# A change to a kernel

A Trainium2 kernel in Tile for eight cores. Each change is traced through the code before it is run; then its result is given, and at the end why.

## The reference

~~~python
import math
import jax, jax.numpy as jnp
from jax import lax
import numpy as np
D_MODEL = 1024
BATCH = 1
SEQ = 1024
DEPTH = 1
HEAD_DIM = 64
N_Q_HEADS = 8
N_KV_HEADS = 2
Q_PER_KV = N_Q_HEADS // N_KV_HEADS
ATTN_WIDTH = N_Q_HEADS * HEAD_DIM
KV_WIDTH = N_KV_HEADS * HEAD_DIM
WINDOW = 128
BLOCK = 128
N_BUCKETS = 32
MAX_DISTANCE = 128
CONV_WIDTH = D_MODEL - ATTN_WIDTH
CONV_GROUPS = 8
CONV_K = 3
IN_PROJ_WIDTH = ATTN_WIDTH + 2 * KV_WIDTH + 3 * CONV_WIDTH
D_FF = -(-8 * D_MODEL // (3 * 256)) * 256
N_MOD = 6
EPS = 1e-6
NEG_INF = -1e30
kernel_name = "hymba_swa_sink_shortconv_adaln_block"
def rmsnorm(x, g):
    xf = x.astype(jnp.float32)
    y = xf * lax.rsqrt(jnp.mean(xf * xf, axis=-1, keepdims=True) + EPS)
    return (y * g.astype(jnp.float32)).astype(x.dtype)
def t5_bucket(dist):
    max_exact = N_BUCKETS // 2
    is_small = dist < max_exact
    d = jnp.maximum(dist, 1).astype(jnp.float32)
    large = max_exact + (jnp.log(d / max_exact) / math.log(MAX_DISTANCE / max_exact)
                         * (N_BUCKETS - max_exact)).astype(jnp.int32)
    large = jnp.minimum(large, N_BUCKETS - 1)
    return jnp.where(is_small, dist, large)
def banded_sink_attention(q, k, v, sinks, rel_bias):
    b, s = q.shape[0], q.shape[1]
    nb = s // BLOCK
    qb = q.reshape(b, nb, BLOCK, N_KV_HEADS, Q_PER_KV, HEAD_DIM)
    kb = k.reshape(b, nb, BLOCK, N_KV_HEADS, HEAD_DIM)
    vb = v.reshape(b, nb, BLOCK, N_KV_HEADS, HEAD_DIM)
    def with_prev(t):
        prev = jnp.concatenate([jnp.zeros_like(t[:, :1]), t[:, :-1]], axis=1)
        return jnp.concatenate([prev, t], axis=2)
    kw, vw = with_prev(kb), with_prev(vb)
    scores = jnp.einsum("bnqkgd,bnskd->bnkgqs", qb, kw).astype(jnp.float32) * (HEAD_DIM ** -0.5)
    qi = jnp.arange(BLOCK, dtype=jnp.int32)[:, None]
    sj = jnp.arange(2 * BLOCK, dtype=jnp.int32)[None, :]
    dist = qi + BLOCK - sj
    bias = rel_bias[t5_bucket(jnp.maximum(dist, 0))]
    bias = jnp.transpose(bias, (2, 0, 1)).reshape(N_KV_HEADS, Q_PER_KV, BLOCK, 2 * BLOCK)
    scores = scores + bias.astype(jnp.float32)
    in_window = (dist >= 0) & (dist < WINDOW)
    key_pos = jnp.arange(nb, dtype=jnp.int32)[:, None] * BLOCK - BLOCK + sj
    valid = in_window[None] & (key_pos >= 0)[:, None, :]
    scores = jnp.where(valid[None, :, None, None], scores, NEG_INF)
    sink = sinks.astype(jnp.float32).reshape(N_KV_HEADS, Q_PER_KV)[None, None, :, :, None, None]
    m = jnp.maximum(jnp.max(scores, axis=-1, keepdims=True), sink)
    p = jnp.exp(scores - m)
    p = p / (jnp.sum(p, axis=-1, keepdims=True) + jnp.exp(sink - m))
    out = jnp.einsum("bnkgqs,bnskd->bnqkgd", p.astype(v.dtype), vw)
    return out.reshape(b, s, ATTN_WIDTH)
def causal_short_conv(u, w):
    s = u.shape[1]
    up = jnp.pad(u, ((0, 0), (CONV_K - 1, 0), (0, 0)))
    return w[0] * up[:, 0:s] + w[1] * up[:, 1:s + 1] + w[2] * up[:, 2:s + 2]
def setup_float32(seed: int = 0) -> dict:
    key = jax.random.key(0)
    ks = jax.random.split(key, 20)
    f32 = jnp.float32
    n = lambda k, shape, scale: (jax.random.normal(k, shape, f32) * scale)
    return {
        "x": n(ks[0], (BATCH, SEQ, D_MODEL), 1.0),
        "c": n(ks[1], (BATCH, D_MODEL), 1.0),
        "rel_bias": n(ks[2], (N_BUCKETS, N_Q_HEADS), 0.5),
        "w_ada": n(ks[3], (DEPTH, D_MODEL, N_MOD * D_MODEL), D_MODEL ** -0.5),
        "b_ada": n(ks[4], (DEPTH, N_MOD * D_MODEL), 0.01),
        "g_norm1": 1.0 + n(ks[5], (DEPTH, D_MODEL), 0.02),
        "w_in": n(ks[6], (DEPTH, D_MODEL, IN_PROJ_WIDTH), D_MODEL ** -0.5),
        "sinks": n(ks[7], (DEPTH, N_Q_HEADS), 1.0),
        "conv_w": n(ks[8], (DEPTH, CONV_K, CONV_WIDTH), CONV_K ** -0.5),
        "g_attn_out": 1.0 + n(ks[9], (DEPTH, ATTN_WIDTH), 0.02),
        "g_conv_out": 1.0 + n(ks[10], (DEPTH, CONV_WIDTH), 0.02),
        "w_out": n(ks[11], (DEPTH, D_MODEL, D_MODEL), D_MODEL ** -0.5),
        "g_norm2": 1.0 + n(ks[12], (DEPTH, D_MODEL), 0.02),
        "w_gu": n(ks[13], (DEPTH, D_MODEL, 2 * D_FF), D_MODEL ** -0.5),
        "w_down": n(ks[14], (DEPTH, D_FF, D_MODEL), D_FF ** -0.5),
        "g_final": 1.0 + n(ks[15], (D_MODEL,), 0.02),
    }
def reference_float32(x, c, rel_bias, w_ada, b_ada, g_norm1, w_in, sinks, conv_w, g_attn_out,
              g_conv_out, w_out, g_norm2, w_gu, w_down, g_final):
    b, s = x.shape[0], x.shape[1]
    cond = jax.nn.silu(c)
    splits = [ATTN_WIDTH, ATTN_WIDTH + KV_WIDTH, ATTN_WIDTH + 2 * KV_WIDTH,
              ATTN_WIDTH + 2 * KV_WIDTH + CONV_WIDTH, ATTN_WIDTH + 2 * KV_WIDTH + 2 * CONV_WIDTH]
    for l in range(DEPTH):
        mod = (cond @ w_ada[l] + b_ada[l])[:, None, :]
        sh1, sc1, g1, sh2, sc2, g2 = jnp.split(mod, N_MOD, axis=-1)
        h = rmsnorm(x, g_norm1[l]) * (1.0 + sc1) + sh1
        proj = h @ w_in[l]
        q, k, v, gate_b, gate_c, xc = jnp.split(proj, splits, axis=-1)
        q = q.reshape(b, s, N_Q_HEADS, HEAD_DIM)
        k = k.reshape(b, s, N_KV_HEADS, HEAD_DIM)
        v = v.reshape(b, s, N_KV_HEADS, HEAD_DIM)
        attn = banded_sink_attention(q, k, v, sinks[l], rel_bias)
        conv = gate_b * causal_short_conv(gate_c * xc, conv_w[l])
        merged = jnp.concatenate([rmsnorm(attn, g_attn_out[l]), rmsnorm(conv, g_conv_out[l])], axis=-1)
        x = x + g1 * (merged @ w_out[l])
        h2 = rmsnorm(x, g_norm2[l]) * (1.0 + sc2) + sh2
        gate, up = jnp.split(h2 @ w_gu[l], 2, axis=-1)
        x = x + g2 * ((jax.nn.silu(gate) * up) @ w_down[l])
    return rmsnorm(x, g_final)
_drawn_inputs = setup_float32
def setup_float32(seed=0):
    import zlib
    import numpy as np
    out = dict(_drawn_inputs(seed))
    spreads = {}
    factors = {'b_ada': 3.245,
     'g_norm1': 3.761,
     'sinks': 29.827,
     'g_attn_out': 69.672,
     'g_conv_out': 68.246,
     'g_norm2': 14.32,
     'g_final': 21.585}
    for name, (base, spread) in spreads.items():
        noise = np.random.default_rng([zlib.crc32(name.encode()), seed]).standard_normal(out[name].shape)
        drawn = base * np.exp(spread * noise) if base else spread * noise
        out[name] = __import__('jax').numpy.asarray(drawn.astype(out[name].dtype))
    for name, factor in factors.items():
        out[name] = (out[name] * factor).astype(out[name].dtype)
    return out
def setup_inputs():
    return {k: jnp.asarray(v).astype(jnp.bfloat16) for k, v in setup_float32(0).items()}
def reference(**inputs):
    out = reference_float32(**{k: v.astype(jnp.float32) for k, v in inputs.items()})
    return jax.tree.map(lambda v: v.astype(jnp.bfloat16), out)
~~~

## The kernel

This version passes the check below.

~~~python
import numpy as np
import ml_dtypes
import concourse.bass as bass
from concourse import masks
from concourse import mybir
AF = mybir.ActivationFunctionType
ALU = mybir.AluOpType
AX = mybir.AxisListType
BF = mybir.dt.bfloat16
F32 = mybir.dt.float32
ALL8 = ("core_a", "core_b", "hbm")
HP = (0, 2, 1, 3)
GROUPS = [list(range(8))]
NEG = -1e30
EPS = 1e-6
F32R = mybir.dt.float32r
def input_shard_spec():
    return {
        "c": (None, ALL8),
        "w_ada": (None, ALL8, None),
        "w_down": (None, ALL8, None),
    }
def _bucket(d):
    import math
    if d < 16:
        return d
    v = 16 + int(np.float32(np.log(np.float32(d) / np.float32(16))) / np.float32(math.log(128 / 16)) * np.float32(16))
    return min(v, 31)
def _consts():
    bf = ml_dtypes.bfloat16
    ident = np.eye(128, dtype=np.float32)
    p = np.arange(128)
    bd = (p[:, None] // 8 == p[None, :] // 8).astype(np.float32)
    oh = np.zeros((33, 383), np.float32)
    for i in range(383):
        d = 255 - i
        if 0 <= d < 128:
            oh[_bucket(d), i] = 1.0
        else:
            oh[32, i] = NEG
    flags = np.zeros((8, 2), np.float32)
    for r in range(8):
        first = (r >> 1) == 0
        flags[r] = (NEG, 0.0) if first else (0.0, 1.0)
    cb = np.concatenate([bd, ident[::-1]], axis=1).astype(bf)
    return cb, oh.astype(bf), flags
def kernel(tc, ins, outs):
    nc = tc.nc
    out = outs[0]
    cb_np, oh_np, flags_np = _consts()
    cb_d = nc.inline_tensor(cb_np, name="k_consts")
    oh_d = nc.inline_tensor(oh_np, name="k_onehot")
    fl_d = nc.inline_tensor(flags_np, name="k_flags")
    ext_d = nc.dram_tensor("ext_bias", [4, 383], BF)
    from contextlib import ExitStack
    with ExitStack() as es:
        pool = es.enter_context(tc.sbuf_pool(name="main", bufs=1))
        work = es.enter_context(tc.sbuf_pool(name="work", bufs=2))
        mm = es.enter_context(tc.psum_pool(name="mm", bufs=8))
        def mmt(shape, dt=F32, nm="mm"):
            return mm.tile(shape, dt, name=nm, tag="mm")
        pid = nc.sync.partition_id()
        g = pid % 2
        t = pid // 2
        T = lambda shape, dt, nm: pool.tile(shape, dt, name=nm)
        es.enter_context(tc.manual_schedule())
        MODP = ((0, 16), (16, 32))
        mod_s = [T([128, n], F32, f"mod_s{i}") for i, (_, n) in enumerate(MODP)]
        mod_r = [T([128, 8, n], F32, f"mod_r{i}") for i, (_, n) in enumerate(MODP)]
        m_s = [T([128, 8, 4, 16], BF, f"m_s{i}") for i in range(2)]
        m_r = [T([128, 8, 4, 16], BF, f"m_r{i}") for i in range(2)]
        h_s = [T([128, 2, 8, 32], BF, f"h_s{i}") for i in range(2)]
        h_r = [T([128, 8, 8, 32], BF, f"h_r{i}") for i in range(4)]
        y_s = [T([128, 2, 1024], BF, f"y_s{i}") for i in range(2)]
        y_r = [T([128, 8, 2, 128], BF, f"y_r{i}") for i in range(3)] + [T([128, 8, 128], BF, f"y_r{i}") for i in (3, 4)]
        o_s = [T([128, 2, 128], BF, f"o_s{i}") for i in range(2)]
        o_r = [T([128, 2, 1024], BF, f"o_r{i}") for i in range(3)] + [T([128, 1024], BF, f"o_r{i}") for i in (3, 4)]
        shared = [z[:] for z in (*mod_r, *m_r, *h_r, *y_r, *o_r)]
        cc = es.enter_context(tc.collective(replica_groups=GROUPS, sems=25, shared_outs=shared))
        sems = list(cc.sems)
        def send(dst, src, **pat):
            s = sems.pop(0)
            inc = cc.remote_dma_broadcast_einops(dst, src, remote_sem=s, **pat)
            cc.wait_inc(s, inc, acquire=[dst])
        c_t = T([128, 1], BF, "c_t")
        wa = T([128, 6144], BF, "wa")
        wada = ins["w_ada"][0]
        oh = T([33, 383], BF, "oh")
        x = ins["x"][0]
        xin = T([128, 3, 1024], BF, "xin")
        halo = (t * 2 + 7) % 8
        sv = T([128, 128], BF, "sv")
        sv2 = T([128, 128], BF, "sv2")
        rb = T([33, 4], BF, "rb")
        ident = T([128, 128], BF, "ident")
        wsrc = T([128, 512], BF, "wsrc")
        mhalf = T([128, 2], F32, "mhalf")
        epst = T([128, 1], F32, "epst")
        ones = T([128, 128], BF, "ones")
        sk = T([128, 4], BF, "sk")
        fl = T([128, 2], F32, "fl")
        cb = T([128, 256], BF, "cb")
        bd = cb[:, 0:128]
        rev = cb[:, 128:256]
        nc.vector.memset(wsrc[:], 0.0)
        nc.vector.memset(rb[:], 1.0)
        nc.vector.memset(sv[:], 0.0)
        nc.vector.memset(sv2[:], 0.0)
        nc.vector.memset(mhalf[:], -0.5)
        nc.vector.memset(epst[:], EPS)
        nc.vector.memset(ones[:], 1.0)
        nc.scalar.dma_start(out=c_t[:], in_=ins["c"][:, :].rearrange("o (p f) -> (o p) f", f=1))
        nc.scalar.dma_start(out=wa[:, 0:1024], in_=wada[:, 0:1024])
        nc.scalar.dma_start(out=wa[:, 1024:2048], in_=wada[:, 1024:2048])
        nc.scalar.dma_start(out=oh[:], in_=oh_d[:, :])
        nc.scalar.preload_act_table_set("natural_log_exp_and_others")
        nc.sync.dma_start(out=rb[0:32, :], in_=ins["rel_bias"][:, bass.ds(g * 4, 4)])
        nc.sync.dma_start(out=xin[:, 2, :], in_=x[bass.ds(t * 256 + 128, 128), :])
        nc.sync.dma_start(out=xin[:, 1, :], in_=x[bass.ds(t * 256, 128), :])
        masks.make_identity(nc, ident[:])
        nc.gpsimd.dma_start(out=sv[0:48, :], in_=ins["b_ada"][0].rearrange("(r p) -> r p", p=128))
        nc.gpsimd.dma_start(out=sv[48:56, :], in_=ins["g_norm1"][0].rearrange("(r p) -> r p", p=128))
        pidp = nc.gpsimd.partition_id()
        gp_ = pidp % 2
        nc.gpsimd.dma_start(out=sv[56:62, :], in_=ins["conv_w"][0][:, bass.ds(gp_ * 256, 256)].rearrange("k (c p) -> k c p", p=128))
        nc.gpsimd.dma_start(out=sk[:], in_=ins["sinks"][:, bass.ds(gp_ * 4, 4)].broadcast_to([128, 4]))
        nc.gpsimd.dma_start(out=fl[:], in_=fl_d[bass.ds(pidp, 1), :].broadcast_to([128, 2]))
        def warm(n):
            ps = mmt([128, 512], nm="warm")
            for _ in range(n):
                nc.tensor.matmul(ps[:], lhsT=wsrc[:, 0:128], rhs=wsrc[:], start=True, stop=True)
        win = ins["w_in"][0].rearrange("(k p) f -> p k f", p=128)
        wgu = ins["w_gu"][0].rearrange("(k p) f -> p k f", p=128)
        wov = ins["w_out"][0].rearrange("(k p) f -> p k f", p=128)
        wq = T([128, 8, 256], BF, "wq")
        wkk = T([128, 8, 2, 64], BF, "wkk")
        wv = T([128, 8, 64], BF, "wv")
        wcv = T([128, 3, 8, 256], BF, "wcv")
        xo = T([128, 1024], BF, "xo")
        wo = T([128, 8, 1024], BF, "wo")
        wg = T([128, 8, 352], BF, "wg")
        wu = T([128, 8, 352], BF, "wu")
        wd = T([128, 3, 1024], BF, "wd")
        def gate(tile_ap):
            nc.gpsimd.memset(tile_ap, 0.0)
        def load1():
            gate(wq[0:1, 0, 0:1])
            nc.sync.dma_start(out=wq[:], in_=win[:, :, bass.ds(g * 256, 256)])
            nc.sync.dma_start(out=wkk[:, :, 0], in_=win[:, :, bass.ds(g * 64 + 512, 64)])
            nc.sync.dma_start(out=xin[:, 0, :], in_=x[bass.ds(halo * 128, 128), :])
            nc.sync.dma_start(out=cb[:], in_=cb_d[:, :])
            nc.sync.dma_start(out=bias[:], in_=bass.AP(ext_d, 0, [[1, 128], [383, 4], [1, 256]]))
            nc.sync.dma_start(out=wv[:], in_=win[:, :, bass.ds(g * 64 + 640, 64)])
            for s in (2, 1, 0):
                nc.sync.dma_start(out=wcv[:, s], in_=win[:, :, bass.ds(g * 256 + 768 + 512 * s, 256)])
            for nm_, r0, n_ in (("g_norm2", 0, 8), ("g_attn_out", 8, 4), ("g_conv_out", 12, 4)):
                nc.sync.dma_start(out=sv2[r0:r0 + n_, :], in_=ins[nm_][0].rearrange("(r p) -> r p", p=128))
            nc.sync.dma_start(out=sv2[16:24, :], in_=ins["g_final"].rearrange("(r p) -> r p", p=128))
            nc.sync.dma_start(out=wa[:, 2048:6144], in_=wada[:, 2048:6144])
            for i in range(2):
                nc.sync.dma_start(out=wo[:, 4 * i:4 * i + 4, 0:512], in_=wov[:, 4 * i:4 * i + 4, 0:512])
        def load3():
            gate(wo[0:1, 0, 512:513])
            nc.sync.dma_start(out=xo[:], in_=x.rearrange("(b r) f -> b r f", r=128)[:, bass.ds(pid * 16, 16), :])
            for i in range(2):
                nc.sync.dma_start(out=wo[:, 4 * i:4 * i + 4, 512:1024], in_=wov[:, 4 * i:4 * i + 4, 512:1024])
        def load4():
            gate(wg[0:1, 0, 0:1])
            nc.sync.dma_start(out=wg[:], in_=wgu[:, :, bass.ds(pid * 352, 352)])
            nc.sync.dma_start(out=wu[:], in_=wgu[:, :, bass.ds(pid * 352 + 2816, 352)])
        def load5():
            gate(wd[0:1, 0, 0:1])
            nc.sync.dma_start(out=wd[:, 0:2, :], in_=ins["w_down"][0][0:256, :].rearrange("(k p) f -> p k f", p=128))
            nc.sync.dma_start(out=wd[0:96, 2, :], in_=ins["w_down"][0][256:352, :])
        def rstd(o, ss, tmp, scale):
            nc.scalar.activation(tmp, ss, AF.Ln, scale=scale, bias=epst[:, 0:1])
            nc.scalar.activation(o, tmp, AF.Exp, scale=-0.5)
        ce = T([128, 1], F32, "ce")
        cond = T([128, 1], BF, "cond")
        nc.scalar.activation(ce[:], c_t[:], AF.Exp, scale=-1.0)
        nc.vector.tensor_scalar(ce[:], ce[:], 1.0, None, op0=ALU.add)
        nc.vector.reciprocal(ce[:], ce[:])
        nc.vector.tensor_tensor(cond[:], c_t[:], ce[:], op=ALU.mult)
        bias = T([128, 4, 256], BF, "bias")
        bias0 = T([128, 4, 256], BF, "bias0")
        ext = T([4, 383], BF, "ext")
        def mod_part(i):
            lo, n = MODP[i]
            ps = mmt([128, n], nm=f"modps{i}")
            for m in range(n):
                nc.tensor.matmul(ps[:, m:m + 1], lhsT=wa[:, (lo + m) * 128:(lo + m + 1) * 128], rhs=cond[:], start=True, stop=True)
            nc.vector.tensor_copy(mod_s[i][:], ps[:])
            send(mod_r[i][:], mod_s[i][:], repeat="R p f -> S p R f")
        mod = T([128, 48], F32, "mod")
        def mod_reduce(i):
            lo, n = MODP[i]
            nc.vector.tensor_reduce(mod[:, lo:lo + n], mod_r[i][:].rearrange("p r f -> p f r"), axis=AX.X, op=ALU.add)
            nc.vector.tensor_tensor(mod[:, lo:lo + n], mod[:, lo:lo + n], svt[:, lo:lo + n], op=ALU.add)
        warm(7)
        mod_part(0)
        extp = mmt([4, 383], nm="extp")
        nc.tensor.matmul(extp[:], lhsT=rb[:], rhs=oh[:], start=True, stop=True)
        nc.vector.tensor_copy(ext[:], extp[:])
        nc.sync.dma_start(out=ext_d[:, :].rearrange("(b a) f -> a b f", a=2), in_=ext[:])
        load1()
        warm(5)
        xss = T([128, 3], F32, "xss")
        xrs = T([128, 3], F32, "xrs")
        xrt = T([128, 3], F32, "xrt")
        h1 = T([128, 8, 384], BF, "h1")
        x12 = [mmt([128, 2, 256], nm=f"x12_{i}") for i in range(4)]
        def xnorm_a(b):
            if b == 1:
                nc.vector.scalar_tensor_tensor(work.tile([128, 1024], BF, name="jk1", tag="P")[:], xin[:, b], 1.0, xin[:, b], op0=ALU.mult, op1=ALU.mult, accum_out=xss[:, b:b + 1])
            else:
                nc.scalar.activation(work.tile([128, 1024], BF, name="jk0", tag="PT")[:], xin[:, b], AF.Square, accum_out=xss[:, b:b + 1])
            rstd(xrs[:, b:b + 1], xss[:, b:b + 1], xrt[:, b:b + 1], 1.0 / 1024)
        def xnorm_b(b):
            dh = work.tile([128, 128], BF, name="dh")
            dl = work.tile([128, 128], BF, name="dl")
            nc.vector.tensor_scalar(dh[:], ident[:], xrs[:, b:b + 1], None, op0=ALU.mult)
            nc.vector.scalar_tensor_tensor(dl[:], ident[:], xrs[:, b:b + 1], dh[:], op0=ALU.mult, op1=ALU.subtract)
            if b == 0:
                pts = [mmt([128, 4, 128], nm=f"xpt{i}") for i in range(2)]
                xT0.extend(pts)
            for k in range(8):
                o = xT0[k // 4][:, k % 4] if b == 0 else x12[k // 2][:, k % 2, (b - 1) * 128:b * 128]
                for i, d in enumerate((dh, dl)):
                    nc.tensor.matmul(o, lhsT=xin[:, b, k * 128:(k + 1) * 128], rhs=d[:], start=i == 0, stop=i == 1)
        xT0 = []
        xnorm_a(2)
        xnorm_a(1)
        xnorm_b(2)
        svp = mmt([128, 128], BF, "svp")
        nc.tensor.transpose(svp[:], sv[:], ident[:])
        svt = T([128, 62], F32, "svt")
        xnorm_b(1)
        nc.vector.tensor_copy(svt[:], svp[:, 0:62])
        mod_reduce(0)
        A1 = T([128, 8], F32, "A1")
        nc.vector.scalar_tensor_tensor(A1[:], mod[:, 8:16], 1.0, svt[:, 48:56], op0=ALU.add, op1=ALU.mult)
        def h1_evac(o, i, k):
            if k < 4:
                nc.scalar.activation(o, i, AF.Identity, scale=A1[:, k:k + 1], bias=mod[:, k:k + 1])
            else:
                nc.vector.tensor_scalar(o, i, A1[:, k:k + 1], mod[:, k:k + 1], op0=ALU.mult, op1=ALU.add)
        for k in (0, 4, 1, 5, 2, 6, 3, 7):
            h1_evac(h1[:, k, 128:384], x12[k // 2][:, k % 2], k)
        nc.gpsimd.tensor_copy(wkk[:, :, 1], wkk[:, :, 0])
        dgw = T([128, 6, 128], BF, "dgw")
        for k in range(6):
            nc.gpsimd.tensor_scalar(dgw[:, k], ident[:], svt[:, 56 + k:57 + k], None, op0=ALU.mult)
        qT = T([128, 2, 256], F32R, "qT")
        kT = T([128, 384], F32R, "kT")
        vv = T([128, 3, 64], BF, "vv")
        KO = (0, 4, 1, 5, 2, 6, 3, 7)
        qp = mmt([128, 2, 256], nm="qp")
        for c in range(2):
            for i, k in enumerate(KO):
                nc.tensor.matmul(qp[:, c], lhsT=wq[:, k, c * 128:(c + 1) * 128], rhs=h1[:, k, 128:384], start=i == 0, stop=i == 7)
            nc.scalar.activation(qT[:, c], qp[:, c], AF.Copy, scale=0.125)
        kp = mmt([128, 256], nm="kp")
        for k in range(8):
            nc.tensor.matmul(kp[:], lhsT=wkk[:, k].rearrange("p a b -> p (a b)"), rhs=h1[:, k, 128:384], start=k == 0, stop=k == 7)
        xnorm_a(0)
        nc.vector.tensor_copy(kT[:, 128:384], kp[:])
        skn = T([128, 4], F32, "skn")
        sk32 = T([128, 4], F32, "sk32")
        def halo_evac():
            for k in (0, 4, 1, 5, 2, 6, 3, 7):
                h1_evac(h1[:, k, 0:128], xT0[k // 4][:, k % 4], k)
        def halo_k():
            kq = mmt([128, 128], nm="kq")
            for k in range(8):
                nc.tensor.matmul(kq[:], lhsT=wkk[:, k].rearrange("p a b -> p (a b)"), rhs=h1[:, k, 0:128], start=k == 0, stop=k == 7)
            nc.vector.tensor_copy(kT[:, 0:128], kq[:])
            vq = mmt([128, 64], nm="vq")
            for k in range(8):
                nc.tensor.matmul(vq[:], lhsT=h1[:, k, 0:128], rhs=wv[:, k], start=k == 0, stop=k == 7)
            nc.scalar.activation(vv[:, 0], vq[:], AF.Copy)
        def vproj():
            vp = mmt([128, 2, 64], nm="vp")
            for b in range(2):
                for k in range(8):
                    nc.tensor.matmul(vp[:, b], lhsT=h1[:, k, (b + 1) * 128:(b + 2) * 128], rhs=wv[:, k], start=k == 0, stop=k == 7)
            nc.scalar.activation(vv[:, 1:3], vp[:], AF.Copy)
        st = {}
        def scores(qb):
            bi = bias0 if qb == 0 else bias
            S = [mmt([128, 2, 256], nm=f"S{j}") for j in range(2)]
            for j in range(2):
                nc.tensor.matmul(S[j][:], lhsT=rev, rhs=bi[:, 2 * j:2 * j + 2], start=True, stop=False)
            for i in (0, 2, 1, 3):
                h = HP[i]
                po = 64 * (h % 2)
                nc.tensor.matmul(S[i // 2][:, i % 2], lhsT=qT[po:po + 64, h // 2, qb * 128:qb * 128 + 128],
                                 rhs=kT[po:po + 64, qb * 128:qb * 128 + 256], start=False, stop=i % 2 == 1)
            mx = work.tile([128, 4], F32, name="mx")
            nm = work.tile([128, 4], F32, name="nm")
            es_ = work.tile([128, 4], F32, name="es_")
            sm = work.tile([128, 4], F32, name="sm")
            P = work.tile([128, 4, 256], BF, name="P", tag="P")
            for j in range(2):
                sl = slice(2 * j, 2 * j + 2)
                nc.vector.tensor_reduce(mx[:, sl], S[j][:], axis=AX.X, op=ALU.max)
                nc.vector.scalar_tensor_tensor(nm[:, sl], mx[:, sl], -1.0, skn[:, sl], op0=ALU.mult, op1=ALU.min)
            for h in range(4):
                nc.scalar.activation(P[:, h], S[h // 2][:, h % 2], AF.Exp, bias=nm[:, h:h + 1], accum_out=sm[:, h:h + 1])
            nc.vector.tensor_tensor(es_[:], sk32[:], nm[:], op=ALU.add)
            nc.scalar.activation(es_[:], es_[:], AF.Exp)
            st[qb] = (P, sm, es_)
        def normp(qb):
            P, sm, es_ = st[qb]
            nc.vector.tensor_tensor(sm[:], sm[:], es_[:], op=ALU.add)
            nc.vector.reciprocal(sm[:], sm[:])
            for h in range(4):
                nc.vector.tensor_scalar(P[:, h], P[:, h], sm[:, h:h + 1], None, op0=ALU.mult)
        def trans(qb):
            P = st[qb][0]
            ptp = mmt([128, 8, 128], BF, "ptp")
            for h in range(4):
                for j in range(2):
                    nc.tensor.transpose(ptp[:, h * 2 + j], P[:, h, j * 128:(j + 1) * 128], ident[:])
            PT = work.tile([128, 8, 128], BF, name="PT", tag="PT")
            nc.scalar.activation(PT[:], ptp[:], AF.Copy)
            st[qb] = PT
        def pv(qb):
            PT = st[qb]
            op_ = mmt([128, 2, 128], nm="op_")
            for i in range(4):
                h = HP[i]
                po = 64 * (h % 2)
                for j in range(2):
                    nc.tensor.matmul(op_[po:po + 64, h // 2], lhsT=vv[:, qb + j], rhs=PT[:, i * 2 + j], start=j == 0, stop=j == 1)
            nc.vector.tensor_copy(m_s[qb][:, :, 0:2, :].rearrange("p s c a -> p c s a"),
                                  op_[:].rearrange("p c (s a) -> p c s a", a=16))
            send(m_r[qb][:].rearrange("p r c a -> p r (c a)"), m_s[qb][:].rearrange("p s c a -> p s (c a)"), rearrange="R P S F -> S P R F")
        cvp = {}
        def conv_pe(qb, c):
            o0 = 128 * qb + 126
            ps = mmt([128, 3, 130], nm="cv")
            for i, s in enumerate((2, 1, 0)):
                for k in range(8):
                    nc.tensor.matmul(ps[:, i], lhsT=wcv[:, s, k, c * 128:(c + 1) * 128], rhs=h1[:, k, o0:o0 + 130], start=k == 0, stop=k == 7)
            cvp[qb, c] = ps
        def conv_u(qb, c):
            ps = cvp[qb, c]
            xs = work.tile([128, 130], BF, name="xs")
            nc.scalar.activation(xs[:], ps[:, 0], AF.Copy)
            u = work.tile([128, 130], BF, name="u")
            nc.vector.tensor_tensor(u[:], ps[:, 1], xs[:], op=ALU.mult)
            if qb == 0:
                nc.vector.tensor_scalar(u[:, 0:2], u[:, 0:2], fl[:, 1:2], None, op0=ALU.mult)
            gb = work.tile([128, 128], F32, name="gb")
            nc.scalar.activation(gb[:], ps[:, 2, 2:130], AF.Copy)
            cvp[qb, c] = (u, gb)
        def conv_t(qb, c):
            u, gb = cvp[qb, c]
            pt = mmt([128, 128], nm="cvt")
            for k in range(3):
                nc.tensor.matmul(pt[:], lhsT=dgw[:, 2 * k + c], rhs=u[:, k:k + 128], start=k == 0, stop=k == 2)
            nc.vector.tensor_tensor(m_s[qb][:, :, 2 + c, :], pt[:].rearrange("p (s a) -> p s a", a=16),
                                    gb[:].rearrange("p (s a) -> p s a", a=16), op=ALU.mult)
        x1T = [T([128, 8, 64], BF, f"x1T{i}") for i in range(2)]
        x1o = T([128, 8, 128], F32, "x1o")
        xas = [T([128, 4, 16, 8], BF, f"xas{i}") for i in range(2)]
        xot = T([128, 8, 128], BF, "xot")
        op = {}
        def op_norm(ch):
            r = m_r[ch]
            sq = work.tile([128, 8, 4, 16], BF, name="sq")
            nc.vector.tensor_tensor(sq[:], r[:], r[:], op=ALU.mult)
            sv_ = sq[:].rearrange("p (t g) c a -> p t g c a", g=2)
            ssp = mmt([128, 2, 64], nm="ssp")
            for ty in range(2):
                n = 0
                for gg in range(2):
                    for c in range(2):
                        nc.tensor.matmul(ssp[:, ty], lhsT=ones[:], rhs=sv_[:, :, gg, ty * 2 + c, :], start=n == 0, stop=n == 3)
                        n += 1
            mg = work.tile([128, 8, 4, 16], BF, name="mg")
            nc.vector.tensor_tensor(mg[:], r[:], gB[:], op=ALU.mult)
            rr = work.tile([128, 2, 64], F32, name="rr")
            rrb = work.tile([128, 2, 64], BF, name="rrb")
            rstd(rrb[:], ssp[:], rr[:], 1.0 / 512)
            mT = work.tile([128, 2, 4, 4, 16], BF, name="mT")
            mv = mg[:].rearrange("p (t g) c a -> p t g c a", g=2)
            mo = mT[:].rearrange("p g c t a -> p t g c a")
            for gg in range(2):
                for ty in range(2):
                    nc.vector.tensor_tensor(mo[:, :, gg, 2 * ty:2 * ty + 2, :], mv[:, :, gg, 2 * ty:2 * ty + 2, :],
                                            rrb[:, ty].rearrange("p (t a) -> p t a", a=16).unsqueeze(2).broadcast_to([128, 4, 2, 16]), op=ALU.mult)
            op[ch] = mT
        def op_mm(ch):
            mT = op[ch]
            for hf in range(2):
                yp = mmt([128, 4, 64], nm="yp")
                for f in range(4):
                    ft = hf * 4 + f
                    n = 0
                    for gg in range(2):
                        for c in range(4):
                            kidx = 2 * gg + c if c < 2 else 4 + 2 * gg + (c - 2)
                            nc.tensor.matmul(yp[:, f], lhsT=wo[:, kidx, ft * 128:(ft + 1) * 128],
                                             rhs=mT[:, gg, c].rearrange("p t a -> p (t a)"), start=n == 0, stop=n == 7)
                            n += 1
                op[ch, hf] = yp
        def op_x1(ch):
            for hf in range(2):
                yp = op[ch, hf]
                tmp = work.tile([128, 4, 64], F32, name="tmp", tag="t3")
                nc.vector.tensor_tensor(tmp[:], yp[:], mod[:, 16 + hf * 4:20 + hf * 4].unsqueeze(2).broadcast_to([128, 4, 64]), op=ALU.mult)
                xv = xot[:, hf * 4:hf * 4 + 4].rearrange("p k (t c a) -> p k t c a", c=2, a=16)
                nc.vector.tensor_tensor(x1T[ch][:, hf * 4:hf * 4 + 4].rearrange("p k (t a) -> p k t a", a=16),
                                        tmp[:].rearrange("p k (t a) -> p k t a", a=16), xv[:, :, :, ch, :], op=ALU.add)
            sq2 = work.tile([128, 8, 64], BF, name="sq2", tag="x2")
            nc.scalar.activation(sq2[:], x1T[ch][:], AF.Square)
            op[ch] = sq2
        def op_h2(ch):
            sq2 = op[ch]
            s2 = mmt([128, 64], nm="s2")
            for ft in range(8):
                nc.tensor.matmul(s2[:], lhsT=ones[:], rhs=sq2[:, ft], start=ft == 0, stop=ft == 7)
            r2 = work.tile([128, 64], F32, name="r2")
            r2b = work.tile([128, 64], BF, name="r2b")
            rstd(r2b[:], s2[:], r2[:], 1.0 / 1024)
            xr2 = work.tile([128, 8, 64], BF, name="xr2")
            nc.vector.tensor_tensor(xr2[:], x1T[ch][:], r2b[:].unsqueeze(1).broadcast_to([128, 8, 64]), op=ALU.mult)
            for ft in range(8):
                o = h_s[ch][:, :, ft, :]
                i = xr2[:, ft].rearrange("p (c a) -> p c a", a=32)
                if ft % 2:
                    nc.scalar.activation(o, i, AF.Identity, scale=A2[:, ft:ft + 1], bias=mod[:, 24 + ft:25 + ft])
                else:
                    nc.vector.tensor_scalar(o, i, A2[:, ft:ft + 1], mod[:, 24 + ft:25 + ft], op0=ALU.mult, op1=ALU.add)
            for pc in range(2):
                send(h_r[(1 - ch) * 2 + pc][:].rearrange("p r k a -> p r (k a)"), h_s[ch][:, pc].rearrange("p k a -> p (k a)"),
                     repeat="R p f -> S p R f")
        def op_xa(ch):
            for tt in range(4):
                nc.vector.tensor_copy(xas[ch][:, tt], x1T[ch][:, :, tt * 16:(tt + 1) * 16].rearrange("p q a -> p a q"))
        def op_tok(ch):
            xp = mmt([128, 4, 128], BF, "xp")
            for tt in range(4):
                nc.tensor.transpose(xp[:, tt], xas[ch][:, tt].rearrange("p a q -> p (a q)"), ident[:])
            nc.vector.tensor_copy(x1o[:].rearrange("p (t c) f -> p t c f", c=2)[:, :, ch, :], xp[:])
        def xo_trans():
            pt = mmt([128, 8, 128], BF, "xopt")
            for k in range(8):
                nc.tensor.transpose(pt[:, k], xo[:, k * 128:(k + 1) * 128], ident[:])
            nc.scalar.activation(xot[:], pt[:], AF.Copy)
        A2 = T([128, 8], F32, "A2")
        GF = T([128, 128], F32, "GF")
        bd32 = T([128, 128], F32, "bd32")
        def rows(dst, src):
            gc_ = work.tile([128, 16, 8], BF, name="gc_", tag="gc_")
            nc.vector.tensor_copy(gc_[:], src.unsqueeze(1).broadcast_to([128, 16, 8]))
            gp = mmt([128, 128], nm="gp")
            nc.tensor.matmul(gp[:], lhsT=gc_[:].rearrange("p a q -> p (a q)"), rhs=ident[:], start=True, stop=True)
            nc.vector.tensor_copy(dst[:], gp[:])
        def fold_g2():
            gc_ = T([128, 8, 128], BF, "g2c")
            nc.vector.tensor_copy(gc_[:], mod[:, 40:48].unsqueeze(2).broadcast_to([128, 8, 128]))
            g2r = T([128, 1024], BF, "g2r")
            for hf in range(2):
                gp = mmt([128, 4, 128], nm="g2p")
                for ft in range(4):
                    nc.tensor.matmul(gp[:, ft], lhsT=gc_[:, hf * 4 + ft], rhs=ident[:], start=True, stop=True)
                nc.scalar.activation(g2r[:, hf * 512:(hf + 1) * 512], gp[:].rearrange("p a b -> p (a b)"), AF.Copy)
            for m in range(3):
                w = HM[m]
                nc.vector.tensor_tensor(wd[0:w, m], wd[0:w, m], g2r[0:w], op=ALU.mult)
        svt2 = T([128, 24], F32, "svt2")
        gB = T([128, 8, 4, 16], BF, "gB")
        def small2():
            sp2 = mmt([128, 128], BF, "sp2")
            nc.tensor.transpose(sp2[:], sv2[:], ident[:])
            nc.vector.tensor_copy(svt2[:], sp2[:, 0:24])
            gBv = gB[:].rearrange("p (t g) (y c) a -> p t g y c a", g=2, c=2)
            for gg in range(2):
                for y in range(2):
                    nc.gpsimd.tensor_copy(gBv[:, :, gg, y], svt2[:, 8 + 4 * y + 2 * gg:10 + 4 * y + 2 * gg].unsqueeze(1).unsqueeze(3).broadcast_to([128, 4, 2, 16]))
        HM = (128, 128, 96)
        nc.vector.tensor_copy(sk32[:].rearrange("p (b a) -> p b a", a=2), sk[:].rearrange("p (a b) -> p b a", b=2))
        nc.vector.tensor_scalar(skn[:], sk32[:], -1.0, None, op0=ALU.mult)
        nc.gpsimd.tensor_copy(bias0[:, :, 128:256], bias[:, :, 128:256])
        nc.gpsimd.tensor_scalar(bias0[:, :, 0:128], bias[:, :, 0:128], fl[:, 0:1], None, op0=ALU.add)
        scores(1)
        vproj()
        xnorm_b(0)
        halo_evac()
        conv_pe(1, 0)
        conv_u(1, 0)
        normp(1)
        conv_pe(1, 1)
        conv_t(1, 0)
        conv_u(1, 1)
        trans(1)
        halo_k()
        conv_t(1, 1)
        pv(1)
        load3()
        small2()
        scores(0)
        mod_part(1)
        conv_pe(0, 0)
        conv_u(0, 0)
        xo_trans()
        op_norm(1)
        normp(0)
        conv_t(0, 0)
        op_mm(1)
        conv_pe(0, 1)
        mod_reduce(1)
        op_x1(1)
        conv_u(0, 1)
        nc.vector.scalar_tensor_tensor(A2[:], mod[:, 32:40], 1.0, svt2[:, 0:8], op0=ALU.add, op1=ALU.mult)
        trans(0)
        conv_t(0, 1)
        op_h2(1)
        pv(0)
        load4()
        load5()
        op_norm(0)
        op_mm(0)
        op_x1(0)
        _hd = [T([128, 3, 2, 128], BF, f"hid{i}") for i in range(2)]
        hid = [_hd[i % 2] for i in range(4)]
        gps = {}
        def gu_mm(pc, m):
            w = HM[m]
            gp = mmt([128, 8, 32], nm="gp")
            up = mmt([128, 8, 32], nm="up")
            for k in range(8):
                nc.tensor.matmul(gp[0:w], lhsT=wg[:, k, m * 128:m * 128 + w], rhs=h_r[pc][:, :, k, :], start=k == 0, stop=k == 7)
            for k in range(8):
                nc.tensor.matmul(up[0:w], lhsT=wu[:, k, m * 128:m * 128 + w], rhs=h_r[pc][:, :, k, :], start=k == 0, stop=k == 7)
            gps[pc, m] = (gp, up)
        def gu_ev(pc, m):
            w = HM[m]
            gp, up = gps[pc, m]
            sl = work.tile([128, 8, 32], BF, name="sl")
            nc.scalar.activation(sl[0:w], gp[0:w], AF.Silu)
            nc.vector.tensor_tensor(hid[pc][0:w, m].rearrange("p t (r a) -> p r t a", a=16),
                                    up[0:w].rearrange("p r (t a) -> p r t a", a=16),
                                    sl[0:w].rearrange("p r (t a) -> p r t a", a=16), op=ALU.mult)
        def gu(pc, hook=None):
            for m in range(3):
                gu_mm(pc, m)
                gu_ev(pc, m)
                if m == 1 and hook:
                    hook()
        def down(pc, tt):
            ys = y_s[pc % 2]
            for n in range(2):
                yp = mmt([128, 512], nm="dp")
                for m in range(3):
                    w = HM[m]
                    nc.tensor.matmul(yp[:], lhsT=hid[pc][0:w, m, tt], rhs=wd[0:w, m, n * 512:(n + 1) * 512],
                                     start=m == 0, stop=m == 2)
                if n == 0:
                    nc.scalar.activation(ys[:, tt, 0:512], yp[:], AF.Copy)
                else:
                    nc.vector.tensor_copy(ys[:, tt, 512:1024], yp[:])
            dst = y_r[pc][:, :, tt] if pc < 3 else y_r[3 + tt][:]
            send(dst, ys[:, tt], rearrange="R (S a) (q f) -> S (a q) R f", sizes={"S": 8, "q": 8})
        def blk(pc, tt):
            return 2 * (2 * (pc % 2) + tt) + 1 - pc // 2
        fs = {}
        def fin_a(ri, bs):
            n = len(bs)
            r = y_r[ri][:]
            t1 = work.tile([128, 4, n, 128], BF, name="t1", tag="P")
            nc.vector.tensor_tensor(t1[:], r[:, 0:4], r[:, 4:8], op=ALU.add)
            t2 = work.tile([128, 2, n, 128], F32, name="t2", tag="PT")
            nc.vector.tensor_tensor(t2[:], t1[:, 0:2], t1[:, 2:4], op=ALU.add)
            t3 = work.tile([128, n, 128], F32, name="t3", tag="t3")
            nc.vector.tensor_tensor(t3[:], t2[:, 0], t2[:, 1], op=ALU.add)
            x2 = work.tile([128, n, 128], F32, name="x2", tag="x2")
            ss = work.tile([128, n], F32, name="ss", tag="ss")
            for i, b in enumerate(bs):
                nc.vector.tensor_tensor(x2[:, i], t3[:, i], x1o[:, b], op=ALU.add)
            for i, b in enumerate(bs):
                nc.vector.scalar_tensor_tensor(t3[:, i], x2[:, i], 1.0, x2[:, i], op0=ALU.mult, op1=ALU.mult, accum_out=ss[:, i:i + 1])
            fs[ri] = (x2, ss)
        def out_send(os_, ov, b):
            send(ov, os_, repeat="R (a q) f -> S (R a) (q f)", sizes={"q": 8})
            nc.sync.dma_start(out=out[0][b * 128:(b + 1) * 128, :], in_=ov)
        def fin_b(ri, bs):
            n = len(bs)
            x2, ss = fs[ri]
            sp = mmt([128, n], nm="sp")
            nc.tensor.matmul(sp[:], lhsT=bd32[:], rhs=ss[:], start=True, stop=True)
            rs = work.tile([128, n], F32, name="rs", tag="rs")
            nc.vector.tensor_scalar(rs[:], sp[:], 1.0 / 1024, EPS, op0=ALU.mult, op1=ALU.add)
            nc.gpsimd.tensor_tensor(rs[:], rs[:], mhalf[:, 0:n], op=ALU.pow)
            for i, b in enumerate(bs):
                nc.vector.scalar_tensor_tensor(o_s[ri % 2][:, i], x2[:, i], rs[:, i:i + 1], GF[:], op0=ALU.mult, op1=ALU.mult)
                out_send(o_s[ri % 2][:, i], o_r[ri][:, i], b)
        def tail_sum(pc, tt):
            r = y_r[2][:, :, tt] if pc == 2 else y_r[3 + tt][:]
            xs2 = mmt([128, 128], nm="xs2")
            nc.tensor.matmul(xs2[:], lhsT=xas[0][:, 2 * (pc % 2) + tt].rearrange("p a q -> p (a q)"), rhs=ident[:], start=True, stop=False)
            for j in range(8):
                nc.tensor.matmul(xs2[:], lhsT=ident[:], rhs=r[:, j], start=False, stop=j == 7)
            ss = work.tile([128, 1], F32, name="ss1", tag="ss1")
            jk = work.tile([128, 128], F32, name="jk", tag="jk")
            nc.scalar.activation(jk[:], xs2[:], AF.Square, accum_out=ss[:])
            fs[pc, tt] = (xs2, ss)
        def tail_out(pc, tt):
            xs2, ss = fs[pc, tt]
            sp = mmt([128, 1], nm="sp")
            nc.tensor.matmul(sp[:], lhsT=bd32[:], rhs=ss[:], start=True, stop=True)
            rt = work.tile([128, 1], F32, name="rt", tag="rt")
            rs = work.tile([128, 1], F32, name="rs1", tag="rs1")
            rstd(rs[:], sp[:], rt[:], 1.0 / 1024)
            oo = o_s[pc % 2][:, tt]
            nc.vector.scalar_tensor_tensor(oo, xs2[:], rs[:, 0:1], GF[:], op0=ALU.mult, op1=ALU.mult)
            out_send(oo, o_r[2][:, tt] if pc == 2 else o_r[3 + tt][:], blk(pc, tt))
        B = lambda pc: [blk(pc, 0), blk(pc, 1)]
        gu_mm(0, 0)
        op_h2(0)
        nc.scalar.preload_act_table_set("silu_and_others")
        gu_ev(0, 0)
        op_xa(1)
        gu_mm(0, 1)
        gu_ev(0, 1)
        op_tok(1)
        gu_mm(0, 2)
        gu_ev(0, 2)
        fold_g2()
        op_xa(0)
        rows(GF, svt2[:, 16:24])
        nc.vector.tensor_copy(bd32[:], bd)
        gu(1)
        down(0, 0)
        down(0, 1)
        gu(2, lambda: fin_a(0, B(0)))
        down(1, 0)
        fin_b(0, B(0))
        down(1, 1)
        gu(3, lambda: fin_a(1, B(1)))
        nc.scalar.preload_act_table_set("natural_log_exp_and_others")
        down(2, 0)
        fin_b(1, B(1))
        down(2, 1)
        down(3, 0)
        tail_sum(2, 0)
        down(3, 1)
        tail_sum(2, 1)
        tail_out(2, 0)
        tail_out(2, 1)
        for tt in range(2):
            tail_sum(3, tt)
            tail_out(3, tt)
~~~

## The check

Each version is built for the chip and then run in the instruction-level simulator with its race detector on. The run must end, and the outputs must be finite and agree with the reference within bounds. A version can fail by a data race, a semaphore race, a deadlock, NaN or inf, wrong values, a read of memory that it has not written, or a refusal by the build. The simulator fills memory that was never written with NaN and refuses most reads of bytes that still belong to an earlier tile. Tile gives a tile its slot at its first write; tiles of one tag take their slots in the order in which the code first writes them, while other ready work may be reordered; a deadlock over slots is found when the kernel is built.

## Change 1, to the kernel above

~~~diff
--- before.py
+++ after.py
@@ -59,11 +59,13 @@
         mm = es.enter_context(tc.psum_pool(name="mm", bufs=8))
         def mmt(shape, dt=F32, nm="mm"):
             return mm.tile(shape, dt, name=nm, tag="mm")
+        T = lambda shape, dt, nm: pool.tile(shape, dt, name=nm)
+        es.enter_context(tc.manual_schedule())
+        oh = T([33, 383], BF, "oh")
+        nc.sync.dma_start(out=oh[:], in_=oh_d[:, :])
         pid = nc.sync.partition_id()
         g = pid % 2
         t = pid // 2
-        T = lambda shape, dt, nm: pool.tile(shape, dt, name=nm)
-        es.enter_context(tc.manual_schedule())
         MODP = ((0, 16), (16, 32))
         mod_s = [T([128, n], F32, f"mod_s{i}") for i, (_, n) in enumerate(MODP)]
         mod_r = [T([128, 8, n], F32, f"mod_r{i}") for i, (_, n) in enumerate(MODP)]
@@ -85,7 +87,6 @@
         c_t = T([128, 1], BF, "c_t")
         wa = T([128, 6144], BF, "wa")
         wada = ins["w_ada"][0]
-        oh = T([33, 383], BF, "oh")
         x = ins["x"][0]
         xin = T([128, 3, 1024], BF, "xin")
         halo = (t * 2 + 7) % 8
@@ -112,7 +113,6 @@
         nc.scalar.dma_start(out=c_t[:], in_=ins["c"][:, :].rearrange("o (p f) -> (o p) f", f=1))
         nc.scalar.dma_start(out=wa[:, 0:1024], in_=wada[:, 0:1024])
         nc.scalar.dma_start(out=wa[:, 1024:2048], in_=wada[:, 1024:2048])
-        nc.scalar.dma_start(out=oh[:], in_=oh_d[:, :])
         nc.scalar.preload_act_table_set("natural_log_exp_and_others")
         nc.sync.dma_start(out=rb[0:32, :], in_=ins["rel_bias"][:, bass.ds(g * 4, 4)])
         nc.sync.dma_start(out=xin[:, 2, :], in_=x[bass.ds(t * 256 + 128, 128), :])
@@ -157,11 +157,11 @@
                 nc.sync.dma_start(out=sv2[r0:r0 + n_, :], in_=ins[nm_][0].rearrange("(r p) -> r p", p=128))
             nc.sync.dma_start(out=sv2[16:24, :], in_=ins["g_final"].rearrange("(r p) -> r p", p=128))
             nc.sync.dma_start(out=wa[:, 2048:6144], in_=wada[:, 2048:6144])
+            nc.sync.dma_start(out=xo[:], in_=x.rearrange("(b r) f -> b r f", r=128)[:, bass.ds(pid * 16, 16), :])
             for i in range(2):
                 nc.sync.dma_start(out=wo[:, 4 * i:4 * i + 4, 0:512], in_=wov[:, 4 * i:4 * i + 4, 0:512])
         def load3():
             gate(wo[0:1, 0, 512:513])
-            nc.sync.dma_start(out=xo[:], in_=x.rearrange("(b r) f -> b r f", r=128)[:, bass.ds(pid * 16, 16), :])
             for i in range(2):
                 nc.sync.dma_start(out=wo[:, 4 * i:4 * i + 4, 512:1024], in_=wov[:, 4 * i:4 * i + 4, 512:1024])
         def load4():
@@ -197,9 +197,9 @@
             nc.vector.tensor_reduce(mod[:, lo:lo + n], mod_r[i][:].rearrange("p r f -> p f r"), axis=AX.X, op=ALU.add)
             nc.vector.tensor_tensor(mod[:, lo:lo + n], mod[:, lo:lo + n], svt[:, lo:lo + n], op=ALU.add)
         warm(7)
-        mod_part(0)
         extp = mmt([4, 383], nm="extp")
         nc.tensor.matmul(extp[:], lhsT=rb[:], rhs=oh[:], start=True, stop=True)
+        mod_part(0)
         nc.vector.tensor_copy(ext[:], extp[:])
         nc.sync.dma_start(out=ext_d[:, :].rearrange("(b a) f -> a b f", a=2), in_=ext[:])
         load1()
@@ -209,31 +209,42 @@
         xrt = T([128, 3], F32, "xrt")
         h1 = T([128, 8, 384], BF, "h1")
         x12 = [mmt([128, 2, 256], nm=f"x12_{i}") for i in range(4)]
+        xsb = T([128, 3], F32, "xsb")
         def xnorm_a(b):
-            if b == 1:
-                nc.vector.scalar_tensor_tensor(work.tile([128, 1024], BF, name="jk1", tag="P")[:], xin[:, b], 1.0, xin[:, b], op0=ALU.mult, op1=ALU.mult, accum_out=xss[:, b:b + 1])
-            else:
-                nc.scalar.activation(work.tile([128, 1024], BF, name="jk0", tag="PT")[:], xin[:, b], AF.Square, accum_out=xss[:, b:b + 1])
-            rstd(xrs[:, b:b + 1], xss[:, b:b + 1], xrt[:, b:b + 1], 1.0 / 1024)
-        def xnorm_b(b):
+            lo = 512 if b else 1024
+            nc.scalar.activation(work.tile([128, 1024], BF, name="jk0", tag="PT")[:, 0:lo], xin[:, b, 0:lo], AF.Square, accum_out=xss[:, b:b + 1])
+            bb = epst[:, 0:1]
+            if b:
+                nc.vector.scalar_tensor_tensor(work.tile([128, 1024], BF, name="jk1", tag="P")[:, 0:512], xin[:, b, 512:1024], 1.0, xin[:, b, 512:1024],
+                                               op0=ALU.mult, op1=ALU.mult, accum_out=xsb[:, b:b + 1])
+                nc.vector.tensor_scalar(xsb[:, b:b + 1], xsb[:, b:b + 1], 1.0 / 1024, EPS, op0=ALU.mult, op1=ALU.add)
+                bb = xsb[:, b:b + 1]
+            nc.scalar.activation(xrt[:, b:b + 1], xss[:, b:b + 1], AF.Ln, scale=1.0 / 1024, bias=bb)
+            nc.scalar.activation(xrs[:, b:b + 1], xrt[:, b:b + 1], AF.Exp, scale=-0.5)
+        dd = {}
+        def xnorm_b(b, mmul=True):
             dh = work.tile([128, 128], BF, name="dh")
             dl = work.tile([128, 128], BF, name="dl")
             nc.vector.tensor_scalar(dh[:], ident[:], xrs[:, b:b + 1], None, op0=ALU.mult)
             nc.vector.scalar_tensor_tensor(dl[:], ident[:], xrs[:, b:b + 1], dh[:], op0=ALU.mult, op1=ALU.subtract)
+            dd[b] = (dh, dl)
+            if mmul:
+                xnorm_c(b)
+        def xnorm_c(b):
             if b == 0:
                 pts = [mmt([128, 4, 128], nm=f"xpt{i}") for i in range(2)]
                 xT0.extend(pts)
             for k in range(8):
                 o = xT0[k // 4][:, k % 4] if b == 0 else x12[k // 2][:, k % 2, (b - 1) * 128:b * 128]
-                for i, d in enumerate((dh, dl)):
+                for i, d in enumerate(dd[b]):
                     nc.tensor.matmul(o, lhsT=xin[:, b, k * 128:(k + 1) * 128], rhs=d[:], start=i == 0, stop=i == 1)
         xT0 = []
         xnorm_a(2)
         xnorm_a(1)
-        xnorm_b(2)
         svp = mmt([128, 128], BF, "svp")
         nc.tensor.transpose(svp[:], sv[:], ident[:])
         svt = T([128, 62], F32, "svt")
+        xnorm_b(2)
         xnorm_b(1)
         nc.vector.tensor_copy(svt[:], svp[:, 0:62])
         mod_reduce(0)
@@ -254,20 +265,21 @@
         kT = T([128, 384], F32R, "kT")
         vv = T([128, 3, 64], BF, "vv")
         KO = (0, 4, 1, 5, 2, 6, 3, 7)
+        xnorm_a(0)
         qp = mmt([128, 2, 256], nm="qp")
         for c in range(2):
             for i, k in enumerate(KO):
                 nc.tensor.matmul(qp[:, c], lhsT=wq[:, k, c * 128:(c + 1) * 128], rhs=h1[:, k, 128:384], start=i == 0, stop=i == 7)
             nc.scalar.activation(qT[:, c], qp[:, c], AF.Copy, scale=0.125)
+        xnorm_b(0, False)
         kp = mmt([128, 256], nm="kp")
         for k in range(8):
             nc.tensor.matmul(kp[:], lhsT=wkk[:, k].rearrange("p a b -> p (a b)"), rhs=h1[:, k, 128:384], start=k == 0, stop=k == 7)
-        xnorm_a(0)
         nc.vector.tensor_copy(kT[:, 128:384], kp[:])
         skn = T([128, 4], F32, "skn")
         sk32 = T([128, 4], F32, "sk32")
-        def halo_evac():
-            for k in (0, 4, 1, 5, 2, 6, 3, 7):
+        def halo_evac(ks):
+            for k in ks:
                 h1_evac(h1[:, k, 0:128], xT0[k // 4][:, k % 4], k)
         def halo_k():
             kq = mmt([128, 128], nm="kq")
@@ -458,18 +470,18 @@
             gp = mmt([128, 128], nm="gp")
             nc.tensor.matmul(gp[:], lhsT=gc_[:].rearrange("p a q -> p (a q)"), rhs=ident[:], start=True, stop=True)
             nc.vector.tensor_copy(dst[:], gp[:])
-        def fold_g2():
+        g2r = T([128, 1024], BF, "g2r")
+        def g2_row():
             gc_ = T([128, 8, 128], BF, "g2c")
             nc.vector.tensor_copy(gc_[:], mod[:, 40:48].unsqueeze(2).broadcast_to([128, 8, 128]))
-            g2r = T([128, 1024], BF, "g2r")
             for hf in range(2):
                 gp = mmt([128, 4, 128], nm="g2p")
                 for ft in range(4):
                     nc.tensor.matmul(gp[:, ft], lhsT=gc_[:, hf * 4 + ft], rhs=ident[:], start=True, stop=True)
                 nc.scalar.activation(g2r[:, hf * 512:(hf + 1) * 512], gp[:].rearrange("p a b -> p (a b)"), AF.Copy)
-            for m in range(3):
-                w = HM[m]
-                nc.vector.tensor_tensor(wd[0:w, m], wd[0:w, m], g2r[0:w], op=ALU.mult)
+        def fold_g2(m):
+            w = HM[m]
+            nc.vector.tensor_tensor(wd[0:w, m], wd[0:w, m], g2r[0:w], op=ALU.mult)
         svt2 = T([128, 24], F32, "svt2")
         gB = T([128, 8, 4, 16], BF, "gB")
         def small2():
@@ -485,42 +497,48 @@
         nc.vector.tensor_scalar(skn[:], sk32[:], -1.0, None, op0=ALU.mult)
         nc.gpsimd.tensor_copy(bias0[:, :, 128:256], bias[:, :, 128:256])
         nc.gpsimd.tensor_scalar(bias0[:, :, 0:128], bias[:, :, 0:128], fl[:, 0:1], None, op0=ALU.add)
+        xnorm_c(0)
+        halo_evac(range(4))
         scores(1)
         vproj()
-        xnorm_b(0)
-        halo_evac()
+        halo_evac(range(4, 8))
         conv_pe(1, 0)
+        normp(1)
         conv_u(1, 0)
-        normp(1)
         conv_pe(1, 1)
         conv_t(1, 0)
         conv_u(1, 1)
         trans(1)
+        mod_part(1)
         halo_k()
         conv_t(1, 1)
+        xo_trans()
         pv(1)
         load3()
         small2()
         scores(0)
-        mod_part(1)
         conv_pe(0, 0)
-        conv_u(0, 0)
-        xo_trans()
         op_norm(1)
         normp(0)
+        conv_u(0, 0)
+        conv_pe(0, 1)
         conv_t(0, 0)
         op_mm(1)
-        conv_pe(0, 1)
         mod_reduce(1)
+        nc.vector.scalar_tensor_tensor(A2[:], mod[:, 32:40], 1.0, svt2[:, 0:8], op0=ALU.add, op1=ALU.mult)
+        conv_u(0, 1)
+        trans(0)
         op_x1(1)
-        conv_u(0, 1)
-        nc.vector.scalar_tensor_tensor(A2[:], mod[:, 32:40], 1.0, svt2[:, 0:8], op0=ALU.add, op1=ALU.mult)
-        trans(0)
         conv_t(0, 1)
-        op_h2(1)
         pv(0)
         load4()
+        op_h2(1)
         load5()
+        op_xa(1)
+        op_tok(1)
+        rows(GF, svt2[:, 16:24])
+        nc.vector.tensor_copy(bd32[:], bd)
+        g2_row()
         op_norm(0)
         op_mm(0)
         op_x1(0)
@@ -619,20 +637,18 @@
             out_send(oo, o_r[2][:, tt] if pc == 2 else o_r[3 + tt][:], blk(pc, tt))
         B = lambda pc: [blk(pc, 0), blk(pc, 1)]
         gu_mm(0, 0)
+        gu_mm(0, 1)
         op_h2(0)
         nc.scalar.preload_act_table_set("silu_and_others")
         gu_ev(0, 0)
-        op_xa(1)
-        gu_mm(0, 1)
         gu_ev(0, 1)
-        op_tok(1)
         gu_mm(0, 2)
         gu_ev(0, 2)
-        fold_g2()
+        for m in range(3):
+            gu_mm(1, m)
+            gu_ev(1, m)
+            fold_g2(m)
         op_xa(0)
-        rows(GF, svt2[:, 16:24])
-        nc.vector.tensor_copy(bd32[:], bd)
-        gu(1)
         down(0, 0)
         down(0, 1)
         gu(2, lambda: fin_a(0, B(0)))
~~~

### Trace

1. Hunks in order.
 - `oh` and its DMA move from the scalar queue to the sync queue, ahead of `pid`; `T` and `manual_schedule` move up.
 - `xo` load moves from `load3` to `load1`.
 - `extp` matmul goes before `mod_part(0)`.
 - `xnorm_a` splits its sum for b=1,2 (`xss`, new `xsb`, tags PT and P); `xnorm_b` gains `xnorm_c` and `dd`; `svp` is transposed first.
 - `xnorm_a(0)` and `xnorm_b(0, False)` move up; `halo_evac(ks)` takes a range.
 - `fold_g2` splits into `g2_row` and `fold_g2(m)`; `g2r` is hoisted.
 - The attention, conv and merge phases are reordered, and so is the first MLP part (tag mm, 8 banks).

2. Names at the head. `T` uses `pool`, defined above it. `oh` is allocated before its DMA, and `oh_d` exists from the inline tensor. `pid` is now read inside the manual schedule, as `nc.gpsimd.partition_id()` already is. The only reader of `oh` is the `extp` matmul, which needs 33 rows; the DMA writes all 33 by 383. `rb` has row 32 from the memset and rows 0-31 from the DMA. Every byte has a writer.

3. `xo` early: does a reader or an older tile conflict? `xo` is its own bufs=1 tile. The DMA writes 8 × 16 = 128 rows by 1024, and `xo_trans` reads it later. The removed place sat behind `gate(wo[...])`, whose memset touches only `wo`; that gate remains for the 512:1024 half. No `xo` dependency went with it.

4. New statistic, b=2. ACT squares `xin[:, 2, 0:512]` into `xss[:, 2:3]`; DVE squares 512:1024 into `xsb[:, 2:3]`. Then `xsb = xsb/1024 + EPS`, and Ln takes `xss/1024 + xsb`, that is, the mean over 1024 plus EPS. Exp with scale -0.5 gives the rsqrt. For b=0, `lo = 1024` and `bb = epst`, so the whole row is in `xss`. The bias is a [128,1] F32 operand, as ScalarE takes per partition. EPS is counted once on each path. The same-engine read after write on `xsb` needs a semaphore per the Trainium skill on VectorE; these are tile accesses, and Tile emits those waits. The values agree.

5. dh/dl, two slots each. Writes: b=2 slot 0, b=1 slot 1, b=0 slot 0. The b=2 matmuls come in `xnorm_b(2)`, before the third write, so slot 0 frees. `dd[0]` is read by `xnorm_c(0)`, and no fourth dh is made. `jk0` is written three times in PT, `jk1` twice in P, and none is read. `P` for qb=1 and then qb=0 follow; `trans(1)` precedes `scores(0)`. Closed.

6. PSUM banks early. `warm`, `extp` and `modps0` are live together: 3. `ext` is copied after the `mod_s` copy on DVE, and neither needs later PE work. Then `svp` plus four `x12` tiles: 5 live. Does `svp`, whose copy comes after both `xnorm_b` calls, block them? Those take at most four further banks, so 5 of 8 suffice. `svt` is then read by `mod_reduce(0)`, `A1` and `dgw`, all later.

7. Halo. `xnorm_c(0)` writes `xpt0` and `xpt1`. `halo_evac(range(4))` reads k=0..3, all in `xT0[0]`, so `xpt0` is complete before evacuation. `scores(1)` adds S0 and S1, giving 3 live, and `vp` makes 4 at most. `halo_evac(range(4, 8))` reads `xT0[1]`. Is h1 0:128 used before that? `scores(1)` reads `kT[:, 128:384]`; `vproj` reads h1 from 128; `conv_pe(1, ·)` reads 254:384. `halo_k` and `conv_pe(0, ·)` (126:256) come after all eight evacuations. `scores(0)` and `pv(0)` follow `halo_k`.

8. `mod_part(1)` before `halo_k`: `wa[:, 2048:6144]` is loaded in `load1`, columns (16+m)·128 up to 6144. Its send now takes the second semaphore and `pv(1)` the third, identically on all cores. Total sends: 2 mod + 2 m + 4 h + 8 y + 8 out = 24, under 25. Could the wait for a peer close a cycle? Each core sends `mod_s[1]` from local data before anything that consumes a peer's `mod_r[1]`, so every peer reaches its send.

9. Conv and merge order. `m_s[1]` columns 2,3 come from `conv_t(1,0)` and `conv_t(1,1)`, both before `pv(1)`. For qb=0, `conv_t(0,0)` and `conv_t(0,1)` both precede `pv(0)`. u/gb/xs slots: third write `conv_u(0,0)` after `conv_t(1,0)`; fourth `conv_u(0,1)` after `conv_t(1,1)`. The widest PSUM place holds cv(0,1), cvt, and two `yp`: 4, then `ptp` after `conv_u(0,1)`. `op_x1(1)` reads `xot`, written by the earlier `xo_trans`, and mod 16:24, after `mod_reduce(1)`. `A2` follows that and `small2`. `op_norm(1)` waits on `m_r[1]`, which peers send in `pv(1)`, needing nothing from `op_norm`. No cycle.

10. `load4`, `op_h2(1)`, `load5`: gates write `wg` and `wd` before their DMAs. `op_xa(1)` reads finished `x1T[1]`, and `op_tok(1)` fills odd blocks of `x1o`. `fin_a` reads blk(0,·)=1,3 and blk(1,·)=5,7, all odd. `rows` uses `svt2[:, 16:24]` from `small2`. `g2_row` reads mod 40:48, covered by MODP (16,32), and writes all 1024 columns of `g2r` in two halves.

11. MLP head. `gu_mm(0,0)`, `gu_mm(0,1)` and `s2` make 5 banks. `gu_mm(0, ·)` reads `h_r[0]`, sent in `op_h2(1)` with index (1-1)·2+0, not in `op_h2(0)`; so putting it before `op_h2(0)` waits on nothing later. `gu_mm(1, m)` reads `h_r[1]`, from the same call. `op_h2(0)` does Ln/Exp before the Silu preload. `fold_g2(m)` for m=0,1,2 scales 128, 128 and 96 rows once each, all before `down(0, 0)`, the first reader of `wd`. `hid[0]` and `hid[1]` are separate tiles, both filled before down. `op_xa(0)` still precedes `tail_sum`.

12. Space grows by `xsb` only, 12 bytes before padding; `g2r` existed already.

13. Weighing: no place gives a missing writer, a ninth bank or a cycle. The riskiest new access is the split `fold_g2(m)` on `wd` with `g2r`, closed by `g2_row()` standing before it and `down(0, 0)` after all three trips. The forecast is a pass, with some risk left in the `oh` DMA issued before the collective context opens.

Verdict before the run: it passes the check (chance of passing: 87 in 100).

### Result

The version passed the check.

## Why change 1 passed

A near version produced NaN or inf:

~~~text
concourse.bass_interp.WorkerFailure: Worker process crashed during simulation: 1 (exit code 1), 2 (exit code 1), 3 (exit code 1), 4 (exit code 1), 5 (exit code 1), 6 (exit code 1), 7 (exit code 1), 8 (exit code 1)
Worker 1 raised bass_rust.NonfiniteError: xopt_610 has 131072 nan elements, 100%
(The other workers' errors are in this exception's `raised`, and on stderr.)
~~~

From that version to this one:

~~~diff
--- before.py
+++ after.py
@@ -158,9 +158,9 @@
             nc.sync.dma_start(out=sv2[16:24, :], in_=ins["g_final"].rearrange("(r p) -> r p", p=128))
             nc.sync.dma_start(out=wa[:, 2048:6144], in_=wada[:, 2048:6144])
+            nc.sync.dma_start(out=xo[:], in_=x.rearrange("(b r) f -> b r f", r=128)[:, bass.ds(pid * 16, 16), :])
             for i in range(2):
                 nc.sync.dma_start(out=wo[:, 4 * i:4 * i + 4, 0:512], in_=wov[:, 4 * i:4 * i + 4, 0:512])
         def load3():
             gate(wo[0:1, 0, 512:513])
-            nc.sync.dma_start(out=xo[:], in_=x.rearrange("(b r) f -> b r f", r=128)[:, bass.ds(pid * 16, 16), :])
             for i in range(2):
                 nc.sync.dma_start(out=wo[:, 4 * i:4 * i + 4, 512:1024], in_=wov[:, 4 * i:4 * i + 4, 512:1024])
~~~

The place that could most easily have broken is `xo_trans()`. This change calls it after `conv_t(1, 1)` and before `pv(1)` and `load3()`. In the kernel before the change it stood after `load3()`, which issued the `xo` DMA.

What keeps it right is the line now in `load1`: `nc.sync.dma_start(out=xo[:], in_=x.rearrange("(b r) f -> b r f", r=128)[:, bass.ds(pid * 16, 16), :])`. It writes all 128 rows by 1024 columns, and `load1()` is called long before the transposes, so the reads become dependent on that DMA.

The near version leaves this same line in `load3`. There the eight transposes of `xo[:, k * 128:(k + 1) * 128]` are traced with no earlier writer. The simulator filled `xo` with NaN, and `xopt_610 has 131072 nan elements, 100%` is exactly 128 × 8 × 128, the whole `xopt` tile.

The rule comes from the code, the check's statement on unwritten memory and the message: a read takes its dependency from writes that the code has already issued. A DMA issued later cannot feed it. Other risks close too: the statistic adds `EPS` once, and each `fold_g2(m)` precedes `down(0, 0)`.

On a chip. No chip run of this version is shown, and a pass in the simulator leaves that open.

The trace in hindsight. The forecast was right. Step 3 decides it, but thinly: it says "`xo_trans` reads it later" without noting that `xo_trans()` itself moved ahead of `load3()`, the very risk the near run exposes.

Step 5 holds: `trans(1)` is called before `scores(0)`, and the three `xnorm_a` calls write `jk0` three times and `jk1` twice.

Step 9 holds where it says "third write `conv_u(0,0)` after `conv_t(1,0)`; fourth `conv_u(0,1)` after `conv_t(1,1)`"; the printed calls confirm that order.

Step 13's doubt about the `oh` DMA before the collective context is settled by the passing run, in the simulator only.

To carry over. When a call that reads a tile is moved earlier in a Tile kernel, find the DMA that first fills that tile and check that its issuing call still comes before the reader.
